# A change to a kernel

A Trainium2 kernel in raw Bass. Each change is traced through the code before it is run; then its result is given, and at the end why.

## The inputs

From the reference program:

~~~python
D_MODEL = 2048
BATCH = 1
SEQ = 512
DEPTH = 1
NORM_EPS = 1e-6
SSD_D_INNER = D_MODEL
SSD_HEAD_DIM = 64
SSD_N_HEADS = SSD_D_INNER // SSD_HEAD_DIM
SSD_D_STATE = 128
SSD_N_GROUPS = 8
SSD_CONV_WIDTH = 4
SSD_CONV_DIM = SSD_D_INNER + 2 * SSD_N_GROUPS * SSD_D_STATE
SSD_CHUNK = 128
HG_D = D_MODEL
HG_N_HEADS = 16
HG_K_DIM = HG_D // HG_N_HEADS
HG_V_DIM = HG_D // HG_N_HEADS
HG_KEY_TOTAL = HG_N_HEADS * HG_K_DIM
HG_VAL_TOTAL = HG_N_HEADS * HG_V_DIM
HG_CHUNK = 64
PEER_HEADS = 8
PEER_N_KEYS = 128
PEER_N_EXPERTS = PEER_N_KEYS * PEER_N_KEYS
PEER_TOPK = 16
PEER_D_QUERY = 256
PEER_D_HALF = PEER_D_QUERY // 2
PEER_TOKEN_BLOCK = 128
IN_SIZES = (SSD_D_INNER, SSD_CONV_DIM, SSD_N_HEADS, HG_KEY_TOTAL, HG_KEY_TOTAL, HG_VAL_TOTAL, HG_D, D_MODEL, D_MODEL)
IN_DIM = SSD_D_INNER + SSD_CONV_DIM + SSD_N_HEADS + 2 * HG_KEY_TOTAL + HG_VAL_TOTAL + HG_D + 2 * D_MODEL
kernel_name = 'hybrid_ssd_hgrn2_peer_block'
_drawn_inputs = setup_inputs
def setup_inputs(seed: int = 0) -> dict:
    key = jax.random.key(seed)
    ks = jax.random.split(key, 24)
    f32 = jnp.float32
    nrm = lambda k, shp, sc: jax.random.normal(k, shp, f32) * sc
    dt0 = jnp.exp(jax.random.uniform(ks[5], (DEPTH, SSD_N_HEADS), f32, np.log(1e-3), np.log(1e-1)))
    return {
        'x': jax.random.normal(ks[0], (BATCH, SEQ, D_MODEL), f32),
        'norm_mix_w': 1.0 + nrm(ks[1], (DEPTH, D_MODEL), 0.02),
        'w_in': nrm(ks[2], (DEPTH, D_MODEL, IN_DIM), D_MODEL ** -0.5),
        'ssd_conv_w': nrm(ks[3], (DEPTH, SSD_CONV_WIDTH, SSD_CONV_DIM), SSD_CONV_WIDTH ** -0.5),
        'ssd_conv_b': nrm(ks[4], (DEPTH, SSD_CONV_DIM), 0.02),
        'ssd_dt_bias': dt0 + jnp.log(-jnp.expm1(-dt0)),
        'ssd_a_log': jnp.log(jax.random.uniform(ks[6], (DEPTH, SSD_N_HEADS), f32, 1.0, 16.0)),
        'ssd_d': 1.0 + nrm(ks[7], (DEPTH, SSD_N_HEADS), 0.1),
        'ssd_norm_w': 1.0 + nrm(ks[8], (DEPTH, SSD_D_INNER), 0.02),
        'hg_lb': nrm(ks[9], (DEPTH + 1, HG_KEY_TOTAL), 0.1),
        'hg_norm_w': 1.0 + nrm(ks[10], (DEPTH, HG_V_DIM), 0.02),
        'w_ssd_br': nrm(ks[11], (DEPTH, SSD_D_INNER, D_MODEL), SSD_D_INNER ** -0.5),
        'w_hg_br': nrm(ks[12], (DEPTH, HG_D, D_MODEL), HG_D ** -0.5),
        'w_out': nrm(ks[13], (DEPTH, D_MODEL, D_MODEL), D_MODEL ** -0.5),
        'norm_ffn_w': 1.0 + nrm(ks[14], (DEPTH, D_MODEL), 0.02),
        'peer_w_q': nrm(ks[15], (DEPTH, D_MODEL, PEER_HEADS * PEER_D_QUERY), D_MODEL ** -0.5),
        'peer_sub_keys': nrm(ks[16], (DEPTH, PEER_HEADS, 2, PEER_N_KEYS, PEER_D_HALF), PEER_D_HALF ** -0.5),
        'peer_u': nrm(ks[17], (DEPTH, PEER_N_EXPERTS, D_MODEL), D_MODEL ** -0.5),
        'peer_v': nrm(ks[18], (DEPTH, PEER_N_EXPERTS, D_MODEL), PEER_HEADS ** -0.5),
        'final_norm_w': 1.0 + nrm(ks[19], (D_MODEL,), 0.02),
    }
def setup_inputs(seed=0):
    import zlib
    import numpy as np
    out = dict(_drawn_inputs(seed))
    spreads = {}
    factors = {'ssd_norm_w': 31.002,
     'hg_lb': 5.271,
     'hg_norm_w': 44.831,
     'final_norm_w': 24.684,
     'norm_ffn_w': 16.513}
    for name, (base, spread) in spreads.items():
        noise = np.random.default_rng([zlib.crc32(name.encode()), seed]).standard_normal(out[name].shape)
        drawn = base * np.exp(spread * noise) if base else spread * noise
        out[name] = __import__('jax').numpy.asarray(drawn.astype(out[name].dtype))
    for name, factor in factors.items():
        out[name] = (out[name] * factor).astype(out[name].dtype)
    return out
~~~

## The kernel

This version passes the check below. Parts that the changes do not touch are left out, as marked.

~~~python
from contextlib import ExitStack, contextmanager
import numpy as np
import concourse.bass as bass
from concourse import mybir
F32 = mybir.dt.float32
F32R = mybir.dt.float32r
U32 = mybir.dt.uint32
ALU = mybir.AluOpType
# ... lines 9 to 14 stand in the diff
KT = D // P
CH = 128
NC = T // CH
EPS = 1e-6
SSD_GROUPS = 8
SSD_HEADS = 32
HPG = SSD_HEADS // SSD_GROUPS
HD = 64
SSD_TILES = 6
CONV = 4
HG_HEADS = 16
HG_TILES = 4
LEVELS = 7
HALVES = [CH >> (l + 1) for l in range(LEVELS)]
PEER_HEADS = 8
KEYS = 128
# ... lines 31 to 34 left out
OWN = CH
REST = T - OWN
NEG = -3.0e38
# ... lines 38 to 41 left out
class Chain:
    def __init__(self, engine, done):
        self.engine, self.done = engine, done
        self.start, self.at, self.per, self.turn = 0, 0, 0, 0
    def after(self, ins):
        self.at += 1
        ins.then_inc(self.done, 1)
        self.engine.wait_ge(self.done, self.turn * self.per + (self.start + self.at))
    def enter(self, turn, per):
        self.start, self.at, self.per, self.turn = self.start + self.at, 0, per, turn
    def leave(self, turns):
        assert self.at == self.per, (self.at, self.per)
        self.start, self.at, self.per, self.turn = self.start + turns * self.per, 0, 0, 0
# ... lines 55 to 58 left out
        def sem(name):
            made.append(ctx.enter_context(nc.semaphore(f"{stage}_{name}")))
            return made[-1]
# ... lines 62 to 67 left out
class Ring:
    def __init__(self, nc, ctx):
        sb = lambda n, dt: ctx.enter_context(nc.sbuf_tensor(f"ring_{n}", [P, 2, D], dt))
        sem = lambda n: ctx.enter_context(nc.semaphore(f"ring_{n}"))
        self.raw, self.high, self.low = sb("raw", F32), sb("high", F32R), sb("low", F32R)
        self.landed = [sem("landed0"), sem("landed1")]
        self.high_ready, self.low_ready, self.used = sem("high_ready"), sem("low_ready"), sem("used")
        self.base = 0
def load_tile(sp, ring, slot, tile, n):
    sp.wait_ge(ring.low_ready, ring.base + n - 1)
    into = ring.raw[:, slot]
    if len(tile.shape) == 3:
        into = into.rearrange("p (a d) -> p a d", a=2)
    sp.dma_start(into, tile).then_inc(ring.landed[slot], 16)
# ... lines 82 to 87 left out
def split_high(nc, act, ring, slot, n, pair):
    act.wait_ge(ring.landed[slot], 16 * pair + (8 * ring.base + 16))
    act.wait_ge(ring.used, ring.base + n + 1)
    nc.scalar.activation(ring.high[:, slot], ring.raw[:, slot], ACT.Copy).then_inc(ring.high_ready, 1)
def split_low(nc, pool, ring, slot, n):
    pool.wait_ge(ring.high_ready, ring.base + n + 1)
    nc.gpsimd.tensor_tensor(ring.low[:, slot], ring.raw[:, slot], ring.high[:, slot].bitcast(F32),
                            ALU.subtract).then_inc(ring.low_ready, 1)
# ... lines 96 to 99 left out
def product(nc, out, high, low, x_high, x_low, steps=range(KT), tokens=slice(0, T),
            wait_piece=None):
    for k in steps:
        if wait_piece is not None and k % PIECE == 0:
            wait_piece(k // PIECE + 1)
        m = slice(k * P, (k + 1) * P)
        nc.tensor.matmul(out, high[:, m], x_high[:, k, tokens], start=(k == 0), stop=False, skip_group_check=True)
        nc.tensor.matmul(out, high[:, m], x_low[:, k, tokens], start=False, stop=False, skip_group_check=True)
        last = nc.tensor.matmul(out, low[:, m], x_high[:, k, tokens], start=False, stop=(k == KT - 1),
                                skip_group_check=True)
    return last
def norm_stage(nc, name, src, weight, work, ones, eps, load=None, split=None, store=None, ring=None,
               first_tiles=None, keep=None, mean=None):
    with ExitStack() as ctx:
        sem = ctx.enter_context(semaphores(nc, name))
        scaled_in = src if mean is None else work
        summed_before = mean is not None
        if mean is None:
            mean = ctx.enter_context(nc.psum_tensor(f"{name}_mean", [P, T], F32))
        rstd = ctx.enter_context(nc.sbuf_tensor(f"{name}_rstd", [P, T], F32))
        landed = [sem(f"landed{q}") for q in range(4)]
        squared, summed, rooted, scaled, high_done, stored, act_done = (
            sem(n) for n in ("squared", "summed", "rooted", "scaled", "high_done", "stored", "act_done"))
# ... lines 123 to 178 left out
        def _(pe):
            if ring is not None:
                nc.tensor.nop().then_inc(ring.used, 2)
            if not summed_before:
                for k in range(KT):
                    pe.wait_ge(squared, k // QUARTER + 1)
                    last = nc.tensor.matmul(mean[:], ones, work[:, k], start=(k == 0), stop=(k == KT - 1))
                last.then_inc(summed, 1)
        @block.vector
        def _(dve):
            for k in range(KT):
                if not summed_before:
                    dve.wait_ge(squared, k // QUARTER + 1)
                ins = nc.vector.tensor_scalar(scaled_in[:, k], src[:, k], weight[:, k:k + 1], None, ALU.mult)
# ... lines 193 to 199 left out
def ssd_stage(nc, dram, ring, h, const, y_out, following):
    G = SSD_GROUPS
    with ExitStack() as ctx:
        sb = lambda n, s, dt=F32: ctx.enter_context(nc.sbuf_tensor(f"sb_ssd_{n}", s, dt))
        ps = lambda n, s: ctx.enter_context(nc.psum_tensor(f"ssd_{n}", s, F32))
        sem = ctx.enter_context(semaphores(nc, "ssd"))
# ... lines 206 to 215 left out
        ones = sb("ones", [P, P], F32R)
# ... lines 217 to 226 left out
        rstd = sb("rstd", [P, T])
# ... lines 228 to 242 left out
        norm_w = sb("norm_w", [P, KT])
        acc = [ps(f"acc{i}", [P, T]) for i in range(2)]
# ... lines 245 to 251 left out
        acc_read = sem("acc_read")
        tanh_done = sem("tanh_done")
# ... lines 254 to 258 left out
        a_done = sem("a_done")
        decayed = sem("decayed")
        mixed_ready = sem("mixed_ready")
        b_done = sem("b_done")
        state_ready = sem("state_ready")
        y_read = sem("y_read")
        gated = sem("gated")
        squared = sem("squared")
        summed = sem("summed")
        rooted = sem("rooted")
# ... lines 269 to 280 left out
            def store(f):
                sp.wait_ge(y_ready, f + 1)
                for t in range(2):
                    sp.dma_start(one(y_out[ds(2 * f + t, 1)]), y_norm[:, t]).then_inc(y_stored, 16)
# ... lines 285 to 347 left out
        def _(pe):
# ... lines 349 to 360 left out
            def turn(dst, src, done):
                for c in range(NC):
                    last = nc.tensor.transpose(dst[:, c * P:(c + 1) * P], src[:, c * CH:(c + 1) * CH],
                                               const["ident"])
                last.then_inc(done, 1)
            def part_a(p, c):
                pe.wait_ge(steps_ready, NC * p + c + 1)
                pe.wait_ge(decayed, NC * p + c + 1)
                high, low = (x[:].rearrange("p h l -> p (h l)") for x in (steps_high, steps_low))
                for o, lhs in ((ps_decay, later), (ps_decay0, ones)):
                    nc.tensor.matmul(o[:], lhs[:], high, start=True, stop=False)
                    nc.tensor.matmul(o[:], lhs[:], low, start=False, stop=True)
                tok = slice(c * CH, (c + 1) * CH)
                nc.tensor.matmul(ps_turn[:, 0:CH], act_in[:, 2, tok], act_in[:, 3, tok],
                                 start=True, stop=True).then_inc(a_done, 1)
            def part_b(p, c):
# ... lines 377 to 381 left out
                for head in range(HPG):
                    part = slice(HD * (head % 2), HD * (head % 2) + HD)
                    o = ps_y[head // 2][part, c * CH:(c + 1) * CH]
                    last = nc.tensor.matmul(o, xdt[:, c, head * HD:(head + 1) * HD], mixed[:, head],
                                            start=True, stop=(c == 0), skip_group_check=True)
                    if c > 0:
                        last = nc.tensor.matmul(o, state[:, head], c_dec[:, head], start=False, stop=True,
                                                skip_group_check=True)
                if c < NC - 1:
                    last = nc.tensor.matmul(ps_state[:], b_tok[:, c], x_dec[:].rearrange("p h d -> p (h d)"),
                                            start=True, stop=True)
                last.then_inc(b_done, 1)
            def body(u, proj, comp, fin):
                p, f = u - 1, u - 2
                for s in range(SSD_TILES):
                    n = SSD_TILES * u + s
                    def half(i):
                        return product(nc, acc[s % 2][:], ring.high[:, s % 2], ring.low[:, s % 2], h[0], h[1],
                                       range(i * KT // 2, (i + 1) * KT // 2))
# ... lines 401 to 412 left out
                    if s == 1:
                        if fin:
                            pe.wait_ge(squared, f + 1)
                            pe.wait_ge(decayed, NC * f + NC + 1)
                            for t in range(2):
                                last = nc.tensor.matmul(ps_decay[:], const["ones"], y_sq[:, t],
# ... lines 419 to 440 left out
        def _(dve):
# ... lines 442 to 472 left out
            def convolve(u, s):
                src, dst = acc[s % 2], conv[:, s]
# ... lines 475 to 477 left out
                for back in range(1, CONV):
                    ins = v.scalar_tensor_tensor(dst[:, back:], src[:, :T - back], w(CONV - 1 - back),
# ... lines 480 to 495 left out
            def make_steps(p, c):
                for steps, part in ((steps_high, adt_high[:].bitcast(F32)), (steps_low, adt[:])):
                    ins = v.tensor_tensor(steps[:], const["upto"].unsqueeze(1).to_broadcast([P, HPG, CH]),
# ... lines 499 to 501 left out
            def next_state(p, c):
                dve.wait_ge(b_done, NC * p + c + 1)
                new = ps_state[:].rearrange("p (h d) -> p h d", h=HPG)
                if c == 0:
                    v.tensor_copy(state[:], new).then_inc(state_ready, 1)
                else:
                    chain.after(v.tensor_tensor(state[:], state[:],
                                                chunk_dec[:].unsqueeze(2).to_broadcast([P, HPG, HD]), ALU.mult))
                    v.tensor_tensor(state[:], state[:], new, ALU.add).then_inc(state_ready, 1)
# ... lines 511 to 523 left out
            def body(u, proj, comp, fin):
                p, f = u - 1, u - 2
                for s in range(SSD_TILES):
                    if s == 0:
                        if fin:
                            dve.wait_ge(b_done, NC * f + NC)
                            for t in range(2):
                                ins = v.scalar_tensor_tensor(y[:, t], act_in[:, t], d_col[:, ds(2 * f + t, 1)],
                                                             ps_y[t][:], ALU.mult, ALU.add)
                            ins.then_inc(y_read, 1)
# ... lines 534 to 547 left out
                    if s == 1:
                        if proj:
                            convolve(u, 1)
                            sigmoid(u, 0)
                        if comp:
                            take_x(p, 1)
                        if fin:
                            dve.wait_ge(rooted, f + 2)
                            dve.wait_ge(y_stored, 32 * f + 32)
                            for t in range(2):
                                ins = v.scalar_tensor_tensor(y_norm[:, t], y[:, t], norm_w[:, ds(2 * f + t, 1)],
                                                             rstd[:], ALU.mult, ALU.mult)
                            ins.then_inc(y_ready, 1)
                    if s == 2:
                        if comp:
                            dve.wait_ge(turned, 3 * p + 3)
                            v.tensor_copy(b_tok[:].rearrange("p c n -> p (c n)"), ps_turn[:]).then_inc(turned_read, 1)
                        if proj:
                            convolve(u, 2)
                            sigmoid(u, 1)
                        if comp:
                            mix(p, 0)
                            make_steps(p, 1)
                    if s >= 3:
                        if proj:
# ... lines 573 to 577 left out
                        if comp:
                            next_state(p, s - 3)
# ... lines 580 to 582 left out
                if proj:
                    sigmoid(u, SSD_TILES - 1)
            body(0, True, False, False)
            body(1, True, True, False)
            with dve.Fori(2, G) as u:
                chain.enter(u - 2, 4 * 3 + 4 + 2 + 1)
                body(u, True, True, True)
            chain.leave(G - 2)
            body(G, False, True, True)
            body(G + 1, False, False, True)
    ring.base += G * SSD_TILES
def hg_stage(nc, dram, ring, h, const, y_out, following):
    H = HG_HEADS
    L7, L8, LK, LQ = LEVELS, LEVELS + 1, LEVELS + 2, LEVELS + 3
    with ExitStack() as ctx:
        sb = lambda n, s, dt=F32: ctx.enter_context(nc.sbuf_tensor(f"sb_hg_{n}", s, dt))
        ps = lambda n, s: ctx.enter_context(nc.psum_tensor(f"hg_{n}", s, F32))
        sem = ctx.enter_context(semaphores(nc, "hg"))
        mask = sb("mask", [P, LEVELS + 1, CH])
        lb = sb("lb", [P, 2, KT])
# ... lines 603 to 608 stand in the diff
        v = sb("v", [P, T])
        og = sb("og", [P, T])
        sg = sb("sg", [P, T])
        b = sb("b", [P, T])
        lev = sb("lev", [P, LEVELS + 4, T])
        qe = sb("qe", [P, T])
        k_end = sb("k_end", [P, NC])
        v_tok = sb("v_tok", [P, NC, P])
        k_tok = sb("k_tok", [P, NC, P])
        masked = sb("masked", [P, LEVELS + 1, CH])
        probs = sb("probs", [P, 2, CH])
        state = sb("state", [P, P])
        o_sq = sb("o_sq", [P, T])
        rstd = sb("rstd", [P, T])
        o_norm = sb("o_norm", [P, T])
        acc = [ps(f"acc{i}", [P, T]) for i in range(2)]
        ps_lev = ps("ps_lev", [P, LEVELS + 1, CH])
        ps_o = ps("ps_o", [P, T])
        ps_state = ps("ps_state", [P, P])
        ps_v = ps("ps_v", [P, T])
        ps_k = ps("ps_k", [P, T])
# ... lines 630 to 652 stand in the diff
            sp.dma_start(lb_in[:], dram["hg_lb"]).then_inc(consts, 16)
            sp.dma_start(norm_w[:], dram["hg_norm_w"]).then_inc(o_stored, 16)
            for s in range(2, HG_TILES):
                load_tile(sp, ring, s % 2, dram["w_hg"][s], s)
# ... lines 657 to 672 stand in the diff
            split_low_all(nc, pool, ring, H * HG_TILES)
        @block.scalar
        def _(act):
            chain = Chain(act, act_done)
# ... lines 677 to 720 stand in the diff
                for c in range(NC):
                    last = nc.tensor.transpose(dst[:, c * P:(c + 1) * P], src[:, c * CH:(c + 1) * CH],
                                               const["ident"])
                last.then_inc(turned, 1)
            def part_a(p, c):
                pe.wait_ge(a_read, NC * p + c + 1)
                tok = slice(c * CH, (c + 1) * CH)
                for l in range(LEVELS):
                    nc.tensor.matmul(ps_lev[:, l], lev[:, l, tok], lev[:, l, tok], start=True, stop=True)
                nc.tensor.matmul(ps_lev[:, LEVELS], lev[:, LK, tok], lev[:, LQ, tok],
                                 start=True, stop=True).then_inc(a_done, 1)
            def part_b(p, c):
# ... lines 733 to 739 stand in the diff
                    pe.wait_ge(state_ready, (NC - 1) * p + c)
                    last = nc.tensor.matmul(ps_o[:, tok], state[:], qe[:, tok], start=False, stop=True)
# ... lines 742 to 801 stand in the diff
            dve.wait_ge(lb_step, 2)
            chain.after(vec.tensor_tensor(lb_max[:], lb_in[:, 0], lb_in[:, 1], ALU.add))
            chain.after(vec.reciprocal(lb_max[:], lb_max[:]))
            chain.after(vec.tensor_tensor(lb[:, 0], lb_in[:, 0], lb_max[:], ALU.mult))
# ... lines 806 to 830 stand in the diff
                if c > 0:
                    dve.wait_ge(probs_ready, NC * p + c)
                vec.tensor_tensor(masked[:], ps_lev[:], mask[:], ALU.mult).then_inc(a_read, 1)
                dve.wait_ge(a_read, NC * p + c + 2)
                vec.tensor_reduce(probs[:, c % 2], masked[:].rearrange("p l t -> p t l"), AX_X,
                                  ALU.add).then_inc(probs_ready, 1)
            def next_state(p, c):
                dve.wait_ge(b_done, NC * p + c + 1)
                if c == 0:
                    vec.tensor_copy(state[:], ps_state[:]).then_inc(state_ready, 1)
# ... lines 841 to 917 stand in the diff
        sb = lambda n, s, dt=F32: ctx.enter_context(nc.sbuf_tensor(f"sb_{name}_{n}", s, dt))
        ps = lambda n, s: ctx.enter_context(nc.psum_tensor(f"{name}_{n}", s, F32))
        sem = ctx.enter_context(semaphores(nc, name))
        y_raw = sb("y_raw", [P, 2, PIECE, T])
        y_high = sb("y_high", [P, KT, T], F32R)
        y_low = sb("y_low", [P, KT, T], F32R)
        half_tanh = sb("half_tanh", [P, T])
        gate = sb("gate", [P, T])
        mixed = sb("mixed", [P, T])
        before = sb("before", [P, T])
        acc = [ps(f"acc{i}", [P, T]) for i in range(2)]
# ... lines 929 to 935 left out
        def _(sp):
# ... lines 937 to 941 left out
            def rest(n, load):
                if load:
                    for s in range(2):
                        load_tile(sp, ring, s, one(w[ds(2 * n + 2 + s, 1)]), 2 * n + 2 + s)
# ... lines 946 to 948 left out
                sp.dma_start(one(dst[ds(n, 1)]), mixed[:]).then_inc(stored, 16)
            with sp.Fori(0, KT - 1) as n:
# ... lines 951 to 958 left out
        def _(act):
            split_high(nc, act, ring, 1, 1, 0)
            for i in range(KT // PIECE):
                act.wait_ge(y_landed[i % 2], 16 * (i // 2) + 16)
                nc.scalar.activation(y_high[:, i * PIECE:(i + 1) * PIECE], y_raw[:, i % 2],
                                     ACT.Copy).then_inc(y_high_ready, 1)
            def body(n):
                act.wait_ge(ring.used, ring.base + 2 * n + 3)
                act.wait_ge(gate_ready, n + 1)
                nc.scalar.activation(half_tanh[:], acc[0][:], ACT.Tanh, scale=0.5).then_inc(gate_tanh, 1)
                split_high(nc, act, ring, 0, 2 * n + 2, n + 1)
            with act.Fori(0, KT - 1) as n:
                body(n)
                split_high(nc, act, ring, 1, 2 * n + 3, n + 1)
            body(KT - 1)
        @block.tensor
        def _(pe):
            def body(n, first):
                pe.wait_ge(ring.low_ready, ring.base + 2 * n + 1)
                if not first:
                    pe.wait_ge(gate_tanh, n)
                product(nc, acc[0][:], ring.high[:, 0], ring.low[:, 0], h[0], h[1]).then_inc(ring.used, 1)
                pe.wait_ge(ring.low_ready, ring.base + 2 * n + 2)
                if not first:
                    pe.wait_ge(mixed_ready, n)
                product(nc, acc[1][:], ring.high[:, 1], ring.low[:, 1], y_high, y_low,
                        wait_piece=(lambda i: pe.wait_ge(y_low_ready, i)) if first else None).then_inc(ring.used, 1)
# ... lines 986 to 989 left out
        def _(dve):
            chain = Chain(dve, vec_done)
            nc.vector.nop().then_inc(gate_ready, 1)
            for i in range(KT // PIECE):
                dve.wait_ge(y_high_ready, i + 1)
                piece = slice(i * PIECE, (i + 1) * PIECE)
                nc.vector.tensor_tensor(y_low[:, piece], y_raw[:, i % 2], y_high[:, piece].bitcast(F32),
                                        ALU.subtract).then_inc(y_low_ready, 1)
            def body(n, first):
                dve.wait_ge(gate_tanh, n + 1)
                if not first:
                    dve.wait_ge(mixed_ready, n)
                nc.vector.tensor_scalar(gate[:], half_tanh[:], 1.0, 0.5, ALU.add, ALU.mult).then_inc(gate_ready, 1)
                dve.wait_ge(gate_ready, n + 2)
                dve.wait_ge(ring.used, ring.base + 2 * n + 4)
                if not first:
                    dve.wait_ge(stored, 16 * n)
                product_done = nc.vector.tensor_tensor(mixed[:], acc[1][:], gate[:], ALU.mult)
                if prior is None:
                    product_done.then_inc(mixed_ready, 1)
                else:
                    chain.after(product_done)
                    dve.wait_ge(before_landed, 16 * n + 16)
                    nc.vector.tensor_tensor(mixed[:], mixed[:], before[:], ALU.add).then_inc(mixed_ready, 1)
# ... lines 1014 to 1018 left out
def out_stage(nc, dram, ring, m, mix, x_mid, mean, ones, following):
    with ExitStack() as ctx:
        sb = lambda n, s, dt=F32: ctx.enter_context(nc.sbuf_tensor(f"sb_out_{n}", s, dt))
        sem = ctx.enter_context(semaphores(nc, "out"))
        raw = sb("raw_mix", [P, 2, PIECE, T])
        m_high, m_low = m
        acc = [ctx.enter_context(nc.psum_tensor(f"out_acc{i}", [P, T], F32)) for i in range(2)]
# ... lines 1026 to 1029 left out
        squared = sem("squared")
        summed = sem("summed")
# ... lines 1032 to 1105 left out
def route_stage(nc, dram, ring, h, const, scratch, row_of, weight, following):
    with ExitStack() as ctx:
        sb = lambda n, s, dt=F32: ctx.enter_context(nc.sbuf_tensor(f"sb_rt_{n}", s, dt))
        ps = lambda n, s: ctx.enter_context(nc.psum_tensor(f"rt_{n}", s, F32))
        sem = ctx.enter_context(semaphores(nc, "rt"))
# ... lines 1111 to 1163 left out
        acc = [ps(f"acc{i}", [P, T]) for i in range(2)]
        ps_score = [ps(f"score{i}", [P, NC, KEYS]) for i in range(2)]
        ps_gate = [ps(f"gate{i}", [P, T]) for i in range(BANKS)]
        acc_read = sem("acc_read")
# ... lines 1168 to 1170 left out
        exp_in, exp_done, gates_ready, turned, vec_done = (
            sem(n) for n in ("exp_in", "exp_done", "gates_ready", "turned", "vec_done"))
        hot_ready = sem("hot_ready")
        made = sem("made")
        taken = sem("taken")
# ... lines 1176 to 1193 left out
            def store(n, key, s):
                sp.wait_ge(acc_read, n + 3)
                sp.dma_start(one(scratch["gelu"][ds(key, 1)]), gelu[:, s]).then_inc(gelu_stored[s], 16)
# ... lines 1197 to 1216 left out
            def turn(i, loads=2):
                for s in range(2):
                    if s < loads:
                        load_keys(2 * i + (FIRST + 3 + s), 2 * i + (BEFORE + 3 + s), 1 - s)
                    store(2 * i + (FIRST + s), 2 * i + (BEFORE + s), s)
# ... lines 1222 to 1256 left out
            def next_high(n, pair, s):
                split_high(nc, act, ring, 1 - s, n + 1, pair + s)
# ... lines 1259 to 1447 left out
def output_stage(nc, dram, ring, x_mid, const, scratch, row_of, weight):
    with ExitStack() as ctx:
        sb = lambda n, s, dt=F32: ctx.enter_context(nc.sbuf_tensor(f"sb_op_{n}", s, dt))
        sem = ctx.enter_context(semaphores(nc, "op"))
# ... lines 1452 to 1462 left out
        ps_out = [ctx.enter_context(nc.psum_tensor(f"op_out{i}", [P, T], F32)) for i in range(OUTS)]
# ... lines 1464 to 1471 left out
        summed = sem("summed")
# ... lines 1473 to 1605 left out
def peer_front(nc, dram, ring, h, const, vecs, mix, scratch, row_of, weight):
    with ExitStack() as tmp:
        x_mid = tmp.enter_context(nc.sbuf_tensor("x_mid_front", [P, KT, T], F32))
        mean = tmp.enter_context(nc.psum_tensor("mean_of_squares", [P, T], F32))
        out_stage(nc, dram, ring, h, mix, x_mid, mean, const["ones"], dram["w_query"])
        work = tmp.enter_context(nc.sbuf_tensor("ffn_work", [P, KT, T], F32))
# ... lines 1612 to 1615 left out
def peer_back(nc, dram, ring, const, vecs, scratch, row_of, weight, out):
    with ExitStack() as ctx:
        x_mid = ctx.enter_context(nc.sbuf_tensor("x_mid_back", [P, KT, T], F32))
        output_stage(nc, dram, ring, x_mid, const, scratch, row_of, weight)
        work = ctx.enter_context(nc.sbuf_tensor("final_work", [P, KT, T], F32))
# ... lines 1621 to 1635 left out
    dram = {n: nc.dram_tensor(n, s, F32, kind="ExternalInput").ap() for n, s in SHAPES.items()}
# ... lines 1637 to 1644 left out
        sb = lambda n, s, dt=F32: ctx.enter_context(nc.sbuf_tensor(n, s, dt))
        const, eps, vecs = load_constants(nc, ctx, dram)
# ... lines 1647 to 1651 left out
                h = [products.enter_context(nc.sbuf_tensor(f"h_{n}", [P, KT, T], F32R)) for n in ("high", "low")]
# ... lines 1653 to 1664 left out
    sb = lambda n, s: ctx.enter_context(nc.sbuf_tensor(n, s, F32))
    shared = {n: sb(f"c_{n}", SHAPES[n]) for n in ("ident", "ones", "later", "upto", "norm_mix_w",
                                                   "norm_ffn_w", "final_norm_w")}
    eps = sb("c_eps", [P, 1])
# ... lines 1669 to 1678 left out
    const = {n: shared[n][:] for n in ("ident", "ones", "later", "upto")}
# ... lines 1680 to 1734 left out
~~~

## The check

Each version is built for the chip and then run in the instruction-level simulator with its race detector on. The run must end, and the outputs must be finite and agree with the reference within bounds. A version can fail by a data race, a semaphore race, a deadlock, NaN or inf, wrong values, a read of memory that it has not written, or a refusal by the build. The simulator fills memory that was never written with NaN and refuses most reads of bytes that still belong to an earlier tile.

## Change 1, to the kernel above

~~~diff
--- before.py
+++ after.py
@@ -9,6 +9,7 @@
 ACT = mybir.ActivationFunctionType
 AX_X = mybir.AxisListType.X
 EXP_LN_SET = "natural_log_exp_and_others"
+EXP_TANH_SET = "exp_and_others"
 P = 128
 T = 512
 D = 2048
@@ -603,6 +604,7 @@
         lb_in = sb("lb_in", [P, 2, KT])
         lb_max = sb("lb_max", [P, KT])
         norm_w = sb("norm_w", [P, 1])
+        eps4 = sb("eps4", [P, 1])
         f = sb("f", [P, T])
         k = sb("k", [P, T])
         q = sb("q", [P, T])
@@ -630,23 +632,26 @@
         consts = sem("consts")
         lb_step = sem("lb_step")
         acc_read = sem("acc_read")
-        f_exp, q_exp, g_exp, f_ready, f_log, b_ready = (
-            sem(n) for n in ("f_exp", "q_exp", "g_exp", "f_ready", "f_log", "b_ready"))
+        f_exp, q_tanh, g_tanh, f_ready, f_log, b_ready = (
+            sem(n) for n in ("f_exp", "q_tanh", "g_tanh", "f_ready", "f_log", "b_ready"))
         turned = sem("turned")
         turned_read = sem("turned_read")
         lev_diff = sem("lev_diff")
         lev_exp = sem("lev_exp")
         lev_ready = sem("lev_ready")
+        k_end_ready = sem("k_end_ready")
         a_done = sem("a_done")
         a_read = sem("a_read")
         probs_ready = sem("probs_ready")
         b_done = sem("b_done")
         state_ready = sem("state_ready")
         squared, summed, rooted = sem("squared"), sem("summed"), sem("rooted")
+        o_weighed = sem("o_weighed")
         o_ready = sem("o_ready")
         o_stored = sem("o_stored")
         act_done, vec_done = sem("act_done"), sem("vec_done")
         block = ctx.enter_context(nc.Block())
+        FIRST_EXP = 5
         @block.sync
         def _(sp):
             sp.dma_start(mask[:], dram["level_mask"]).then_inc(consts, 16)
@@ -657,16 +662,17 @@
             def store(p):
                 sp.wait_ge(o_ready, p + 2)
                 sp.dma_start(one(y_out[ds(p, 1)]), o_norm[:]).then_inc(o_stored, 16)
-            for s in range(HG_TILES):
-                load_tile(sp, ring, s % 2, dram["w_hg"][HG_TILES + s], HG_TILES + s)
-            with sp.Fori(2, H) as u:
+            for n in range(HG_TILES, 3 * HG_TILES):
+                load_tile(sp, ring, n % 2, dram["w_hg"][n], n)
+            with sp.Fori(3, H) as u:
                 for s in range(HG_TILES):
                     n = HG_TILES * u + s
                     load_tile(sp, ring, s % 2, one(dram["w_hg"][ds(n, 1)]), n)
-                store(u - 2)
+                    if s == 1:
+                        store(u - 3)
             load_ahead(sp, ring, H * HG_TILES, following)
-            store(H - 2)
-            store(H - 1)
+            for p in range(H - 3, H):
+                store(p)
             sp.wait_ge(o_stored, 16 + 16 * H)
         @block.gpsimd
         def _(pool):
@@ -677,44 +683,54 @@
             nc.scalar.preload_act_table_set(EXP_LN_SET)
             act.wait_ge(lb_step, 1)
             nc.scalar.activation(lb_in[:], lb_in[:], ACT.Exp).then_inc(lb_step, 1)
-            def body(u, proj, comp):
-                p = u - 1
-                for s in range(HG_TILES):
+            def body(u, proj, comp, fin):
+                p, e = u - 1, u - 2
+                def next_high(s):
                     n = HG_TILES * u + s
-                    if proj:
-                        split_high(nc, act, ring, (s + 1) % 2, n + 1, 2 * u + (s + 1) // 2)
-                    if s == 0 and proj:
-                        act.wait_ge(ring.used, ring.base + n + 3)
-                        act.wait_ge(lev_ready, u + 1)
-                        nc.scalar.activation(f[:], acc[0][:], ACT.Exp, scale=-1.0).then_inc(f_exp, 1)
-                        act.wait_ge(f_ready, u + 1)
-                        nc.scalar.activation(b[:], f[:], ACT.Ln).then_inc(f_log, 1)
-                    if s == 1 and proj:
-                        act.wait_ge(ring.used, ring.base + n + 3)
-                        nc.scalar.activation(sg[:], acc[1][:], ACT.Exp, scale=-1.0).then_inc(q_exp, 1)
-                    if s == 2:
-                        if proj:
-                            act.wait_ge(lev_diff, u + 1)
-                            nc.scalar.activation(lev[:, 0:LK], lev[:, 0:LK], ACT.Exp).then_inc(lev_exp, 1)
-                        if comp:
-                            act.wait_ge(b_done, NC * p + NC)
-                            nc.scalar.activation(o_sq[:], ps_o[:], ACT.Square).then_inc(squared, 1)
-                    if s == 3:
-                        if comp:
-                            act.wait_ge(summed, p + 1)
-                            chain.after(nc.scalar.activation(rstd[:], ps_k[:], ACT.Ln, bias=const["eps"],
-                                                             scale=1.0 / P))
-                            nc.scalar.activation(rstd[:], rstd[:], ACT.Exp, scale=-0.5).then_inc(rooted, 1)
-                        if proj:
-                            act.wait_ge(ring.used, ring.base + n + 3)
-                            act.wait_ge(acc_read, HG_TILES * u + 4)
-                            nc.scalar.activation(sg[:], acc[1][:], ACT.Exp, scale=-1.0).then_inc(g_exp, 1)
-            body(0, True, False)
-            with act.Fori(1, H) as u:
-                chain.enter(u - 1, 1)
-                body(u, True, True)
-            chain.leave(H - 1)
-            body(H, False, True)
+                    split_high(nc, act, ring, (s + 1) % 2, n + 1, 2 * u + (s + 1) // 2)
+                nc.scalar.preload_act_table_set(EXP_LN_SET)
+                if proj:
+                    next_high(0)
+                if fin:
+                    act.wait_ge(summed, e + 1)
+                    chain.after(nc.scalar.activation(rstd[:], ps_k[:], ACT.Ln, bias=eps4[:], scale=1.0 / P))
+                    nc.scalar.activation(ps_k[:], rstd[:], ACT.Exp, scale=-0.5).then_inc(rooted, 1)
+                if proj:
+                    act.wait_ge(ring.used, ring.base + HG_TILES * u + 3)
+                    act.wait_ge(lev_ready, u + 1)
+                    nc.scalar.activation(f[:], acc[0][:], ACT.Exp, scale=-1.0).then_inc(f_exp, 1)
+                    next_high(1)
+                    act.wait_ge(f_ready, u + 1)
+                    nc.scalar.activation(b[:], f[:], ACT.Ln).then_inc(f_log, 1)
+                    nc.scalar.preload_act_table_set(EXP_TANH_SET)
+                    act.wait_ge(ring.used, ring.base + HG_TILES * u + 4)
+                    nc.scalar.activation(sg[:], acc[1][:], ACT.Tanh, scale=0.5).then_inc(q_tanh, 1)
+                    next_high(2)
+                    act.wait_ge(lev_diff, 2 * u + 1)
+                    nc.scalar.activation(lev[:, 0:FIRST_EXP], lev[:, 0:FIRST_EXP], ACT.Exp).then_inc(lev_exp, 1)
+                    act.wait_ge(lev_diff, 2 * u + 2)
+                    nc.scalar.activation(lev[:, FIRST_EXP:LK], lev[:, FIRST_EXP:LK], ACT.Exp).then_inc(lev_exp, 1)
+                    act.wait_ge(lev_exp, 2 * u + 2)
+                    if comp:
+                        act.wait_ge(state_ready, (NC - 1) * p + (NC - 1))
+                    nc.scalar.activation(k_end[:], lev[:, L7].rearrange("p (c t) -> p c t", c=NC)[:, :, CH - 1],
+                                         ACT.Copy).then_inc(k_end_ready, 1)
+                if comp:
+                    act.wait_ge(b_done, NC * p + NC)
+                    nc.scalar.activation(o_sq[:], ps_o[:], ACT.Square).then_inc(squared, 1)
+                if proj:
+                    next_high(3)
+                    act.wait_ge(ring.used, ring.base + HG_TILES * u + 6)
+                    act.wait_ge(acc_read, HG_TILES * u + 4)
+                    nc.scalar.activation(sg[:], acc[1][:], ACT.Tanh, scale=0.5).then_inc(g_tanh, 1)
+            body(0, True, False, False)
+            body(1, True, True, False)
+            with act.Fori(2, H) as u:
+                chain.enter(u - 2, 1)
+                body(u, True, True, True)
+            chain.leave(H - 2)
+            body(H, False, True, True)
+            body(H + 1, False, False, True)
         @block.tensor
         def _(pe):
             def turn(dst, src):
@@ -733,7 +749,7 @@
                 tok = slice(c * CH, (c + 1) * CH)
                 pe.wait_ge(probs_ready, NC * p + c + 1)
                 if c == 0:
-                    pe.wait_ge(o_ready, p + 1)
+                    pe.wait_ge(o_weighed, p + 1)
                     pe.wait_ge(turned_read, 2 * p + 2)
                 last = nc.tensor.matmul(ps_o[:, tok], v_tok[:, c], probs[:, c % 2], start=True, stop=(c == 0))
                 if c > 0:
@@ -742,60 +758,67 @@
                 if c < NC - 1:
                     last = nc.tensor.matmul(ps_state[:], k_tok[:, c], v_tok[:, c], start=True, stop=True)
                 last.then_inc(b_done, 1)
-            def body(u, proj, comp):
-                p = u - 1
-                for s in range(HG_TILES):
+            def body(u, proj, comp, fin):
+                p, e = u - 1, u - 2
+                def half(s, i):
                     n = HG_TILES * u + s
-                    def half(i):
-                        if not proj:
-                            return
-                        if i == 0:
-                            pe.wait_ge(ring.low_ready, ring.base + n + 1)
-                            pe.wait_ge(acc_read, n + 1)
-                        last = product(nc, acc[s % 2][:], ring.high[:, s % 2], ring.low[:, s % 2], h[0], h[1],
-                                       range(i * KT // 2, (i + 1) * KT // 2))
-                        if i == 1:
-                            last.then_inc(ring.used, 1)
-                    half(0)
-                    if comp:
-                        if s == 0:
-                            pe.wait_ge(lev_ready, p + 2)
-                            turn(ps_v, v)
-                            pe.wait_ge(rooted, p + 1)
-                            turn(ps_k, lev[:, L8])
-                            part_a(p, 0)
-                        if s == 1:
-                            part_b(p, 0)
-                            part_a(p, 2)
-                        if s == 2:
-                            part_b(p, 2)
-                        if s == 3:
-                            pe.wait_ge(squared, p + 1)
-                            nc.tensor.matmul(ps_k[:], const["ones"], o_sq[:], start=True, stop=True).then_inc(summed, 1)
-                    half(1)
-                    if comp:
-                        if s == 0:
-                            part_a(p, 1)
-                        if s == 1:
-                            part_b(p, 1)
-                            part_a(p, 3)
-                        if s == 2:
-                            part_b(p, 3)
-            body(0, True, False)
-            with pe.Fori(1, H) as u:
-                body(u, True, True)
-            body(H, False, True)
+                    if not proj:
+                        return
+                    if i == 0:
+                        pe.wait_ge(ring.low_ready, ring.base + n + 1)
+                        pe.wait_ge(acc_read, n + 1)
+                    last = product(nc, acc[s % 2][:], ring.high[:, s % 2], ring.low[:, s % 2], h[0], h[1],
+                                   range(i * KT // 2, (i + 1) * KT // 2))
+                    if i == 1:
+                        last.then_inc(ring.used, 1)
+                half(0, 0)
+                if fin:
+                    pe.wait_ge(squared, e + 1)
+                    nc.tensor.matmul(ps_k[:], const["ones"], o_sq[:], start=True, stop=True).then_inc(summed, 1)
+                if comp:
+                    pe.wait_ge(lev_ready, p + 2)
+                    turn(ps_v, v)
+                    part_a(p, 0)
+                half(0, 1)
+                if comp:
+                    pe.wait_ge(o_ready, p + 1)
+                    turn(ps_k, lev[:, L8])
+                    part_a(p, 1)
+                half(1, 0)
+                if comp:
+                    part_b(p, 0)
+                    part_a(p, 2)
+                half(1, 1)
+                if comp:
+                    part_b(p, 1)
+                    part_a(p, 3)
+                half(2, 0)
+                if comp:
+                    part_b(p, 2)
+                half(2, 1)
+                if comp:
+                    part_b(p, 3)
+                half(3, 0)
+                half(3, 1)
+            body(0, True, False, False)
+            body(1, True, True, False)
+            with pe.Fori(2, H) as u:
+                body(u, True, True, True)
+            body(H, False, True, True)
+            body(H + 1, False, False, True)
         @block.vector
         def _(dve):
             chain = Chain(dve, vec_done)
             vec = nc.vector
             vec.nop().then_inc(acc_read, 2)
             vec.nop().then_inc(a_read, 1)
+            vec.nop().then_inc(o_weighed, 1)
             vec.nop().then_inc(o_ready, 1)
-            vec.nop().then_inc(rooted, 1)
             vec.nop().then_inc(lev_ready, 1)
+            vec.memset(eps4[:], 4.0 * EPS)
             dve.wait_ge(consts, 32)
             dve.wait_ge(o_stored, 16)
+            chain.after(vec.tensor_scalar(norm_w[:], norm_w[:], 0.5, None, ALU.mult))
             chain.after(vec.tensor_tensor(lb_max[:], lb_in[:, 0], lb_in[:, 1], ALU.max))
             vec.tensor_tensor(lb_in[:], lb_in[:], lb_max[:].unsqueeze(1).to_broadcast([P, 2, KT]),
                               ALU.subtract).then_inc(lb_step, 1)
@@ -806,25 +829,23 @@
             chain.after(vec.tensor_scalar(lb[:, 1], lb[:, 0], -1.0, 1.0, ALU.mult, ALU.add))
             def take_f(u):
                 dve.wait_ge(f_exp, u + 1)
-                ins = vec.tensor_scalar(sg[:], f[:], 1.0, None, ALU.add)
-                ins.then_inc(acc_read, 1)
+                vec.tensor_scalar(sg[:], f[:], 1.0, None, ALU.add).then_inc(acc_read, 1)
                 dve.wait_ge(acc_read, HG_TILES * u + 3)
                 chain.after(vec.reciprocal(sg[:], sg[:]))
                 vec.tensor_scalar(f[:], sg[:], lb[:, 1, ds(u, 1)], lb[:, 0, ds(u, 1)],
                                   ALU.mult, ALU.add).then_inc(f_ready, 1)
                 dve.wait_ge(f_ready, u + 1)
                 chain.after(vec.tensor_scalar(k[:], f[:], -1.0, 1.0, ALU.mult, ALU.add))
+            def sum_logs(u):
                 dve.wait_ge(f_log, u + 1)
                 for c in range(NC):
                     tok = slice(c * CH, (c + 1) * CH)
                     ins = vec.tensor_tensor_scan(b[:, tok], const["ones"][:, 0:CH], b[:, tok], 0.0,
                                                  ALU.mult, ALU.add)
                 ins.then_inc(b_ready, 1)
-            def swish(dst, src, exp_done, value, taken):
-                dve.wait_ge(exp_done, value)
-                chain.after(vec.tensor_scalar(sg[:], sg[:], 1.0, None, ALU.add))
-                chain.after(vec.reciprocal(sg[:], sg[:]))
-                vec.tensor_tensor(dst[:], src[:], sg[:], ALU.mult).then_inc(acc_read, 1)
+            def twice_swish(dst, src, tanh_done, value, taken):
+                dve.wait_ge(tanh_done, value)
+                vec.scalar_tensor_tensor(dst[:], sg[:], 1.0, src[:], ALU.add, ALU.mult).then_inc(acc_read, 1)
                 dve.wait_ge(acc_read, taken)
             def take_probs(p, c):
                 dve.wait_ge(a_done, NC * p + c + 1)
@@ -841,77 +862,92 @@
                 else:
                     vec.scalar_tensor_tensor(state[:], state[:], k_end[:, c:c + 1], ps_state[:],
                                              ALU.mult, ALU.add).then_inc(state_ready, 1)
-            def exponents(u, p, comp):
+            halves = lambda x, w: x.rearrange("p (n a w) -> p n a w", a=2, w=w)
+            def exponents(u):
                 dve.wait_ge(b_ready, u + 1)
                 for l, w in enumerate(HALVES):
-                    if l == 3 and comp:
-                        next_state(p, 2)
-                    halves = lambda x: x.rearrange("p (n a w) -> p n a w", a=2, w=w)
-                    src, dst = halves(b[:]), halves(lev[:, l])
-                    n = T // (2 * w)
-                    ref = src[:, :, 0, w - 1:w].to_broadcast([P, n, w])
+                    src, dst = halves(b[:], w), halves(lev[:, l], w)
+                    ref = src[:, :, 0, w - 1:w].to_broadcast([P, T // (2 * w), w])
                     vec.tensor_tensor(dst[:, :, 1, :], src[:, :, 1, :], ref, ALU.subtract)
-                    vec.tensor_tensor(dst[:, :, 0, :], ref, src[:, :, 0, :], ALU.subtract)
+                    ins = vec.tensor_tensor(dst[:, :, 0, :], ref, src[:, :, 0, :], ALU.subtract)
+                    if l == FIRST_EXP - 1:
+                        ins.then_inc(lev_diff, 1)
                 vec.tensor_copy(lev[:, L7], b[:])
                 chunks = lambda x: x.rearrange("p (c t) -> p c t", c=NC)
                 vec.tensor_tensor(chunks(lev[:, L8]), chunks(b[:])[:, :, CH - 1:CH].to_broadcast([P, NC, CH]),
                                   chunks(b[:]), ALU.subtract).then_inc(lev_diff, 1)
             def weigh(u, p, comp):
-                dve.wait_ge(lev_exp, u + 1)
                 for l, w in enumerate(HALVES):
-                    halves = lambda x: x.rearrange("p (n a w) -> p n a w", a=2, w=w)
-                    dst = halves(lev[:, l])
-                    vec.tensor_tensor(dst[:, :, 1, :], dst[:, :, 1, :], halves(q[:])[:, :, 1, :], ALU.mult)
-                    vec.tensor_tensor(dst[:, :, 0, :], dst[:, :, 0, :], halves(k[:])[:, :, 0, :], ALU.mult)
+                    if l == 0:
+                        dve.wait_ge(lev_exp, 2 * u + 1)
+                    if l == FIRST_EXP:
+                        dve.wait_ge(lev_exp, 2 * u + 2)
+                    dst = halves(lev[:, l], w)
+                    vec.tensor_tensor(dst[:, :, 1, :], dst[:, :, 1, :], halves(q[:], w)[:, :, 1, :], ALU.mult)
+                    vec.tensor_tensor(dst[:, :, 0, :], dst[:, :, 0, :], halves(k[:], w)[:, :, 0, :], ALU.mult)
                 vec.tensor_copy(lev[:, LK], k[:])
                 vec.tensor_copy(lev[:, LQ], q[:])
                 if comp:
                     dve.wait_ge(b_done, NC * p + NC)
                 vec.tensor_tensor(qe[:], lev[:, L7], q[:], ALU.mult)
-                vec.tensor_copy(k_end[:], lev[:, L7].rearrange("p (c t) -> p c t", c=NC)[:, :, CH - 1])
+                dve.wait_ge(k_end_ready, u + 1)
                 vec.tensor_tensor(lev[:, L8], lev[:, L8], k[:], ALU.mult).then_inc(lev_ready, 1)
                 dve.wait_ge(lev_ready, u + 2)
-            def body(u, proj, comp):
-                p = u - 1
+            def body(u, proj, comp, fin):
+                p, e = u - 1, u - 2
                 n = HG_TILES * u
                 if comp:
                     dve.wait_ge(turned, 2 * p + 1)
                     vec.tensor_copy(v_tok[:].rearrange("p c v -> p (c v)"), ps_v[:]).then_inc(turned_read, 1)
+                if fin:
+                    dve.wait_ge(rooted, e + 1)
+                    dve.wait_ge(o_weighed, e + 2)
+                    vec.tensor_tensor(o_norm[:], o_norm[:], ps_k[:], ALU.mult).then_inc(o_ready, 1)
+                if comp:
+                    take_probs(p, 0)
+                if proj:
+                    take_f(u)
+                if comp:
                     dve.wait_ge(turned, 2 * p + 2)
                     vec.tensor_copy(k_tok[:].rearrange("p c v -> p (c v)"), ps_k[:]).then_inc(turned_read, 1)
-                    take_probs(p, 0)
                     take_probs(p, 1)
                 if proj:
-                    take_f(u)
+                    sum_logs(u)
                 if comp:
                     next_state(p, 0)
                     take_probs(p, 2)
                     next_state(p, 1)
+                if proj:
+                    twice_swish(q, acc[1], q_tanh, u + 1, n + 4)
+                    if comp:
+                        dve.wait_ge(a_done, NC * p + NC)
+                    exponents(u)
+                if comp:
                     take_probs(p, 3)
-                if proj:
-                    swish(q, acc[1], q_exp, u + 1, n + 4)
-                    exponents(u, p, comp)
-                    dve.wait_ge(ring.used, ring.base + n + 5)
-                    vec.tensor_copy(v[:], acc[0][:]).then_inc(acc_read, 1)
-                if comp and not proj:
                     next_state(p, 2)
                 if proj:
                     weigh(u, p, comp)
+                    dve.wait_ge(ring.used, ring.base + n + 5)
+                    vec.tensor_copy(v[:], acc[0][:]).then_inc(acc_read, 1)
+                    dve.wait_ge(acc_read, n + 5)
                 if comp:
-                    dve.wait_ge(rooted, p + 2)
+                    dve.wait_ge(b_done, NC * p + NC)
                     dve.wait_ge(o_stored, 16 * p + 16)
-                    chain.after(vec.scalar_tensor_tensor(o_norm[:], ps_o[:], norm_w[:, 0:1], rstd[:],
-                                                         ALU.mult, ALU.mult))
-                    vec.tensor_tensor(o_norm[:], o_norm[:], og[:], ALU.mult).then_inc(o_ready, 1)
-                    dve.wait_ge(o_ready, p + 2)
+                    if fin:
+                        dve.wait_ge(o_ready, e + 2)
+                    vec.scalar_tensor_tensor(o_norm[:], ps_o[:], norm_w[:, 0:1], og[:],
+                                             ALU.mult, ALU.mult).then_inc(o_weighed, 1)
+                    dve.wait_ge(o_weighed, p + 2)
                 if proj:
-                    swish(og, acc[1], g_exp, u + 1, n + 6)
-            body(0, True, False)
-            with dve.Fori(1, H) as u:
-                chain.enter(u - 1, 2 + 2 + 1 + 2)
-                body(u, True, True)
-            chain.leave(H - 1)
-            body(H, False, True)
+                    twice_swish(og, acc[1], g_tanh, u + 1, n + 6)
+            body(0, True, False, False)
+            body(1, True, True, False)
+            with dve.Fori(2, H) as u:
+                chain.enter(u - 2, 2)
+                body(u, True, True, True)
+            chain.leave(H - 2)
+            body(H, False, True, True)
+            body(H + 1, False, False, True)
     ring.base += H * HG_TILES
 def mix_stage(nc, name, w, ring, h, y_src, prior, dst, following):
     with ExitStack() as ctx:
~~~

### Trace

1. The diff in order.
 - A name `EXP_TANH_SET`; SBUF `eps4` [128,1].
 - Semaphores `q_tanh`, `g_tanh`, `k_end_ready`, `o_weighed`; constant `FIRST_EXP`.
 - SP: tiles 4..11 loaded outside the loop, then `Fori(3, H)` with `store(u - 3)` after s==1.
 - ACT: body gains `fin`. Tanh replaces Exp for `sg`, Exp of `lev` is split in two, `k_end` is written here, and `ps_k` receives the final Exp.
 - PE: the mean matmul moves one trip later, `turn(ps_k, ...)` waits on `o_ready`, and `part_b` waits on `o_weighed`.
 - DVE: `norm_w` is halved, `twice_swish` appears, the copy into `v` moves behind `weigh`, and `o_norm` is made in two parts over two trips.

2. Algebra. 1+tanh(x/2) is 2·sigmoid(x), so q and og are doubled. Doubled q doubles o, mean square becomes 4·ms, and `eps4` = 4·EPS gives rstd/2, which cancels the doubled o. Doubled og is cancelled by `norm_w` times 0.5. The values agree.

3. Are `eps4` and `norm_w` ready? The memset precedes the chained DVE ops. ACT first reads `eps4` at u=2 after `summed` 1, far behind DVE increments. `norm_w` is scaled after `o_stored` 16. Both are written before use.

4. `acc_read`. It starts at 2; in trip u: f gives 4u+3, q 4u+4, v 4u+5, g 4u+6. DVE order is now take_f, q, v, og, so the values keep their meaning. PE tile 4u+2 waits 4u+3, tile 4u+3 waits 4u+4, the next tile 4u+4 waits 4u+5. The accumulators are covered.

5. SP for deadlock. DVE at trip u waits `o_stored` 16p+16, that is store u-2. SP issues it in iteration u+1 after loading tile 4u+5, whose wait is `low_ready` 4u+4 (tile 4u+3). ACT splits that tile in `next_high(2)`, needing only product 4u+1, before any DVE weighing. `store(u-2)` waits `o_ready` u, given by DVE fin earlier in trip u. At u=16, store 14 waits 16, given in DVE trip 16. The tail of `load_ahead` is left out, but its printed position asks nothing later by the same `load_tile` rule. No cycle shows.

6. `k_end`. ACT waits `state_ready` 3p+3, so all three updates of p have finished; DVE waits `k_end_ready` u+1 before multiplying L8 and before the next `next_state`. ACT's state wait needs `next_state(p, 2)`, which DVE reaches before `weigh`; PE's `part_b(p, 2)` needs only `acc_read` 4u+3 and tile 4u+2, split in `next_high(1)`. It progresses.

7. `lev`. For exponents, DVE waits `a_done` 4p+4, so all level reads are over; L8 was read by `turn(ps_k)` and DVE waited `turned` 2p+2. `lev_diff` and `lev_exp` rise by two per trip, matching 2u+1 and 2u+2. The first half covers levels 0..4, the second 5, 6, L7 and L8. Consistent.

8. `ps_k`. PE mean for e, then ACT Ln, chained Exp into `ps_k` (fp32, legal), `rooted` e+1, DVE multiply, `o_ready` e+2 = p+1, then PE `turn(ps_k)` waits p+1. At u=1 the initial nop supplies 1. The bank passes from engine to engine in order.

9. `v`: who orders its write before PE's transpose? PE has
 `pe.wait_ge(lev_ready, p + 2)` then `turn(ps_v, v)`.
 Before the change the copy into `v` stood ahead of `weigh`, so `lev_ready` covered it. Now DVE runs `weigh` (increment and wait of `lev_ready` u+2), then `wait_ge(ring.used, n + 5)`, then `vec.tensor_copy(v[:], acc[0][:]).then_inc(acc_read, 1)`. In a middle trip, u=5, p=4: PE first runs `half(0, 0)` with `acc_read` 21, and the copy at u=4 gives exactly 4·4+5 = 21. That closes all trips with `proj`.

10. The last comp trip, `body(H, False, True, True)`: u=16, p=15, e=14. `half(0, 0)` returns at `if not proj`, so the wait on `acc_read` 65 does not happen. PE's remaining waits are `squared` 15 and `lev_ready` 17. Could `squared` 15 carry it? ACT increments it in trip 15 after `b_done` 60 and the `k_end` copy, neither behind the copy into `v`. `lev_ready` 17 comes from the L8 multiply at u=15, issued before the copy. PE's last `acc_read` wait was 64 for tile 63, given by q. The copy produces 65, which PE never awaits. So PE transposes `v` while DVE may be writing it, and nothing orders the two.

11. `ps_o`. The old DVE read waited on `rooted`, hence behind the Square. Now ACT runs Square on `ps_o` after `b_done` 4p+4, and DVE's `scalar_tensor_tensor` reads `ps_o` after the same `b_done` 4p+4. DVE's other waits (`used`, `o_stored`, `o_ready`) do not depend on `squared` p+1. The Trainium skill's PSUM page says two engines on one bank and quadrant collide, reads against reads included. At u=16 both are released by the same final increment. This is a second unordered pair, a bank conflict, on every comp trip from u=1.

12. Remaining places. `o_sq` is rewritten only after `b_done` of p, behind PE's mean of e. PE's overwrite of `ps_o` waits `o_weighed` p+1 and `squared` p, both present. `sg` is handed over by `f_ready` and `acc_read` 4u+4.

13. Weighing. No deadlock, value fault or space fault (`eps4` itself holds 4 bytes per partition) is found. Two unordered pairs remain: the simultaneous reads of `ps_o`, met first if the check counts reads of one bank, and the write and read of `v` at the last comp trip, a plain read-write race. Both lead to the same forecast, a data race.

Verdict before the run: it fails with a data race (chance of passing: 5 in 100).

### Result

The version failed with a data race.

~~~text
PsumBankConflict: PSUM bank conflict (core 0): DVE READ(hg_ps_o) and the earlier Activation READ(hg_ps_o) both use PSUM bank 4, partitions 0-31, and nothing orders them: the earlier instruction is Activation instruction #235 and engine DVE is only synchronized with Activation instructions through #234.
Prior Instruction I-2974 : ACT Activation wait:S[hg_b_done]>=4 out=[dt.float32@sb_hg_o_sq_set:[[512, 128], [1, 512]]] in=[dt.float32@hg_ps_o_set:[[512, 128], [1, 512]], 0, 1, 0] func=ActivationFunctionType.Square  update:S[hg_squared]++1
Current Instruction I-4113 : DVE TensorScalarPtr wait:S[hg_o_stored]>=16 out=[dt.float32@sb_hg_o_norm_set:[[512, 128], [1, 512]]] in=[dt.float32@hg_ps_o_set:[[512, 128], [1, 512]], dt.float32@sb_hg_norm_w_set:[[1, 128], [1, 1]], dt.float32@sb_hg_og_set:[[512, 128], [1, 512]]] op0=AluOpType.mult reverse0=False op1=AluOpType.mult reverse1=False apply_transpose=False is_tensor_scalar_addr=False is_scalar_tensor_tensor=True is_tensor_tensor_scan=False negate_second_output=False  update:S[hg_o_weighed]++1
~~~

## Trying a fix

Step 11 found it: Activation #235, the Square of `ps_o` in bank 4, is unordered with DVE's I-4113. DVE must wait for `squared` at p + 1. Step 10's write of `v` also needs PE to wait for `acc_read` before `turn(ps_v, v)`.

~~~diff
--- before.py
+++ after.py
@@ -778,4 +778,5 @@
                 if comp:
                     pe.wait_ge(lev_ready, p + 2)
+                    pe.wait_ge(acc_read, HG_TILES * p + 5)
                     turn(ps_v, v)
                     part_a(p, 0)
@@ -933,4 +934,5 @@
                 if comp:
                     dve.wait_ge(b_done, NC * p + NC)
+                    dve.wait_ge(squared, p + 1)
                     dve.wait_ge(o_stored, 16 * p + 16)
                     if fin:
~~~

The Square for p raises `squared` to p + 1 after `b_done`, so DVE's read follows it. The copy into `v` for p raises `acc_read` to 4p + 5, also in the last trip. The new risk is a deadlock, but the Square needs only `k_end_ready` work and `b_done`, both supplied before DVE's new wait, and DVE makes the copy without PE's next trip. No other unordered pair shows in the printed stage, so a pass is likely. Chance of passing: 87 in 100.

The patched version passed the check.

The run confirms that the two waits together pass, though not on a chip; neither hunk ran alone. They cure both pairs and give up the overlap of Square with DVE's read of `ps_o`, which the bank rule forbids, and of PE's turn of `v` with the copy into it. The kept `b_done` wait is redundant, as is PE's new wait in trips with `proj`. The forecast's "the Square needs only" is too narrow: ACT's queue puts, for example, `act.wait_ge(summed, e + 1)` ahead of it. What that queue needs from DVE, DVE supplies before its new wait.

## Why change 1 failed

The Trainium skill's PSUM page gives the deciding rule: two engines may not use one bank and quadrant at once, reads against reads included. It says that colliding reads raise `PSUM_COLLISION` and mostly return wrong data. Before the change, `rooted`, which followed Square, stood ahead of DVE's read, and the copy into `v` stood ahead of the `lev_ready` increment. No chip was run.

The trace in hindsight. The forecast was right, and step 11 decided it by the reported cause. The message settles step 13's doubt whether the checker counts two reads: it does.

Step 6 is false where it says "`part_b(p, 2)` needs only `acc_read` 4u+3 and tile 4u+2". It also waits for `probs_ready` 4p+3 and `state_ready` 3p+2. DVE supplies both before `next_state(p, 2)`, so no cycle follows.

Steps 9 and 10 recount correctly. The patched version lacks this second fault: `pe.wait_ge(acc_read, HG_TILES * p + 5)` asks for 65 at p = 15. No run shows that race by itself.

Step 5 rested partly on the left-out body of `load_ahead`. Its "needing only product 4u+1" is too narrow: `next_high(2)` also waits for `ring.landed` and stands in ACT's queue behind `act.wait_ge(f_ready, u + 1)`. SP loads tile 4u+3 behind `store(u - 3)`, whose `o_ready` DVE gives in trip u-1, and DVE gives `f_ready` before its wait on `o_stored`, so no cycle follows.

To carry over. When a change moves a semaphore wait to a later trip, or moves a write behind the increment that announced it, list every read and write that the wait or the increment also ordered. Include two engines that only read the same PSUM bank and quadrant, and the last trip, where a projection's waits drop out.
